# A change to a kernel

A Trainium2 kernel in raw Bass. Each change is traced through the code before it is run; then its result is given, and at the end why.

## The inputs

From the reference program:

~~~python
D_MODEL = 1024
BATCH = 1
SEQ = 512
DEPTH = 1
DEC_BATCH = 8
DEC_SEQ = 1
PAST_LEN = 4096
PAGE_SIZE = 128
N_META = 16
MLA_HEADS = 8
Q_LORA = 384
KV_LORA = 256
NOPE_DIM = 64
ROPE_DIM = 32
V_DIM = 64
ROPE_THETA = 10000.0
Q_BLOCK = 128
RET_HEADS = 4
RET_DK = 128
RET_DV = 128
RET_CHUNK = 128
D_FF = 2816
CONV_W = 3
LN_EPS = 1e-5
RMS_EPS = 1e-6
ALPHA = (2 * DEPTH) ** 0.25
BETA = (8 * DEPTH) ** -0.25
IN_SIZES = (Q_LORA, KV_LORA, ROPE_DIM, RET_HEADS * RET_DK, RET_HEADS * RET_DK, RET_HEADS * RET_DV, RET_HEADS * RET_DV, D_MODEL, D_MODEL)
N_IN = Q_LORA + KV_LORA + ROPE_DIM + 2 * RET_HEADS * RET_DK + 2 * RET_HEADS * RET_DV + 2 * D_MODEL
kernel_name = 'mla_retention_convffn_hybrid_step'
~~~

The reference program's inputs, by name, type and shape:

~~~text
x_prompt: float32 [1, 512, 1024]
x_sample: float32 [8, 1, 1024]
cache_kv_latent: float32 [1, 320, 128, 256]
cache_k_rope: float32 [1, 320, 128, 32]
state_retention: float32 [1, 8, 4, 128, 128]
state_ffn_conv: float32 [1, 8, 2, 2816]
page_table: int32 [8, 32]
meta_tokens: float32 [16, 1024]
ln0_g: float32 [1024]
ln0_b: float32 [1024]
w_in: float32 [1, 1024, 4768]
q_norm_g: float32 [1, 384]
kv_norm_g: float32 [1, 256]
w_uq: float32 [1, 384, 8, 96]
w_uk: float32 [1, 256, 8, 64]
w_uv: float32 [1, 256, 8, 64]
ret_gn_g: float32 [1, 512]
w_attn_out: float32 [1, 512, 1024]
w_ret_out: float32 [1, 512, 1024]
w_o: float32 [1, 1024, 1024]
ln1_g: float32 [1, 1024]
ln1_b: float32 [1, 1024]
w_ffn_in: float32 [1, 1024, 5632]
conv_w: float32 [1, 3, 2816]
conv_b: float32 [1, 2816]
w_ffn_out: float32 [1, 2816, 1024]
ln2_g: float32 [1, 1024]
ln2_b: float32 [1, 1024]
~~~

## The kernel

This version passes the check below. Parts that the changes do not touch are left out, as marked.

~~~python
from contextlib import ExitStack, contextmanager
import numpy as np
import concourse.bass as bass
from concourse import mybir
ALU = mybir.AluOpType
ACT = mybir.ActivationFunctionType
F32 = mybir.dt.float32
F32R = mybir.dt.float32r
I32 = mybir.dt.int32
AX = mybir.AxisListType.X
P = 128
D = 1024
KT = D // P
SEQ, META, DEC = 512, 16, 8
COLS = DEC + META + SEQ
# ... lines 16 to 18 left out
HEADS, NOPE, ROPE, VD = 8, 64, 32, 64
QD_ = NOPE + ROPE
QL, KVL = 384, 256
# ... lines 22 to 26 left out
NCH = 8
# ... lines 28 to 83 left out
class Count:
    def __init__(self, sem, step=1, start=0):
        self.sem, self.step, self.n, self.term, self.inside = sem, step, start, 0, False
    def add(self, k=1):
        assert not k or not Count.looping or self.inside, f"not declared in the loop: {self.sem}"
        self.n += k
    def after(self, k=1):
        self.add(k)
        assert self.n > 0, f"a wait against zero: {self.sem}"
        return self.term + self.n * self.step
    looping = False
@contextmanager
def loop(eng, count, per):
    with eng.Fori(0, count) as i:
        begun = {}
        for c, k in per.items():
            begun[c], c.term, c.inside = c.n, i * (k * c.step), True
        Count.looping = True
        yield i
        Count.looping = False
        bad = {str(c.sem): (c.n - begun[c], k) for c, k in per.items() if c.n - begun[c] != k}
        assert not bad, f"counts per iteration differ (found, declared): {bad}"
    for c, k in per.items():
        c.n += (count - 1) * k
        c.term, c.inside = 0, False
def build(nc, ins, outs):
    ctx = ExitStack()
    with ctx:
# ... lines 112 to 116 left out
        base = -(-nc.sbuf_base // 32) * 32
        top = [0]
        def fixed(name, shape, dt=F32):
            n = int(np.prod(shape[1:])) * 4
            t = nc.alloc_sbuf_tensor_at(name, shape, dt, offset=base + top[0])
            top[0] += -(-n // 32) * 32
            return t
        XH = fixed("x_hi", [P, KT, COLS], F32R)
        XL = fixed("x_lo", [P, KT, COLS], F32R)
# ... lines 126 to 129 left out
        AT = fixed("attn_T", [P, 4, COLS])
        BT = fixed("ret_T", [P, 4, COLS])
        TT = nc.alloc_sbuf_tensor_at("sum_T", [P, KT, COLS], F32, offset=base + ab_off)
        SQ = fixed("square_consts", [P, 5, P])
        SMALL = fixed("small_consts", [P, 66])
# ... lines 135 to 139 left out
        QS = fixed("q_sample", [P, HEADS, DEC])
# ... lines 141 to 147 left out
        IDX = fixed("page_rows", [P, DEC, NCH + 1], I32)
        IDB = fixed("page_rows_now", [P, 2, NCH + 1], I32)
        CN8 = fixed("latent_new_T", [P, 2, DEC])
        KR8 = fixed("rope_new_T", [P, DEC])
        arena = top[0]
        def at(name, off, shape, dt=F32):
            n = int(np.prod(shape[1:])) * 4
            assert arena + off + n <= nc.sbuf_usable_end - base, (name, arena + off + n, nc.sbuf_usable_end - base)
            assert off % 32 == 0, name
            return nc.alloc_sbuf_tensor_at(name, shape, dt, offset=base + arena + off)
        def plan(start, *items):
            got, off = [], start
            for name, shape, *dt in items:
                got.append(at(name, off, shape, *dt))
                off += -(-int(np.prod(shape[1:])) * 4 // 32) * 32
            return got, off
        IDENT, ONES, MEAN, CENTRE, CAUSAL = (SQ[:, j, :] for j in range(5))
        (XK, GB0), e0 = plan(0, ("x_tok", [P, NT, D]), ("ln0_gb", [P, 2, D]))
        e0 = max(e0, 32768)
        (VR, CN), _ = plan(e0 + 21760, ("vec_rows", [P, 2, P]), ("conv_rows", [16, 2, 1408]))
        (RR, HC, RQ, RK, RV, RG, SW, TP, RQD, KDEC, VTOK, KTOK0, VBLK, INT, IN0, RS, ST, OT, OC, OSQ,
         ORS), e1 = plan(
            e0, ("ret_rope", [P, 2, COLS]), ("ret_head", [P, RH, 2 * P + T0 + 8]), ("rq", [P, COLS]),
            ("rk", [P, COLS]), ("rv", [P, COLS]), ("rg", [P, COLS]), ("rot_swap", [P, COLS]),
            ("rot_tmp", [P, COLS]), ("rq_dec", [P, 4, P]), ("k_dec", [P, NT, P]), ("v_tok", [P, NT, P]),
            ("k_tok0", [P, P]), ("v_blocks", [P, DEC, P]), ("inner", [P, 4, P]), ("inner0", [P, T0]),
            ("states", [P, NT, P]), ("state_s", [P, DEC, P]), ("o_T", [P, COLS]), ("o_cent", [P, COLS]),
            ("o_sq", [P, COLS]), ("o_rstd", [P, COLS]))
        (CTOK, QN, CNT, MR, KRT, KRO, UQ, UK, TQ, QT, KTB, VB, UKT, SG), e2 = plan(
            32768, ("c_tok", [P, NT, KVL]), ("q_lat", [P, 3, COLS]), ("c_lat", [P, 2, COLS]),
            ("mla_rope", [P, COLS]), ("k_rope_T", [P, COLS]), ("k_rope_tok", [P, NT, ROPE]),
            ("w_uq", [P, 3, 2, P]), ("w_uk", [P, 2, P]), ("rope_tmp", [P, 2, COLS]), ("q_heads", [P, 2, COLS]),
            ("k_heads", [P, 2, COLS]), ("v_pair", [P, NT, P]), ("w_uk_T", [P, 2, 2, P]),
            ("gate_out", [P, 2, 2, COLS]))
        (QSQ, RIN), _ = plan(e2, ("lat_sq", [P, 3, COLS]), ("lat_rms", [P, COLS]))
        (EX, SD, PTS), e3 = plan(e2, ("probs", [P, 2, 528]), ("diag", [P, 2, P]), ("probs_T", [P, 2, NT, P]))
# ... lines 184 to 197 stand in the diff
            ("attn_lo", [P, 4, COLS], F32R), ("ret_hi", [P, 4, COLS], F32R), ("ret_lo", [P, 4, COLS], F32R),
            ("gated", [P, 2, 2, COLS]))
        GG = nc.alloc_sbuf_tensor_at("gates", [P, 2, 2, 2, COLS], F32, offset=base)
        YK = at("y_tok", 84000, [P, NT, D])
        assert e5 <= 84000
        GB1 = at("ln1_gb", 68608, [P, 2, D])
        NH = FFN_TILES[0]
        (FH, FL, AB, ACC, GL, HF), e6 = plan(
            0, ("ffn_hi", [P, NH, COLS], F32R), ("ffn_lo", [P, NH, COLS], F32R), ("a_rows", [P, 2, 2 + META + SEQ]),
            ("conv_acc", [P, 2, COLS]), ("gelu", [P, 2, COLS]), ("h_f32", [P, 2, COLS]))
        (GB2, CST), e7 = plan(e6, ("ln2_gb", [P, 2, D]), ("conv_out", [P, 3, P]))
        assert e7 <= 84000, e7
        assert KT * COLS * 4 == 2 * 4 * COLS * 4
        PS = ctx.enter_context(nc.psum_tensor("PS", [P, 8, 512], F32))
# ... lines 212 to 220 left out
        g_scr = nc.dram_tensor("gate_scratch", (2, KT, P, COLS), F32, kind="Internal").ap()
# ... lines 222 to 225 left out
        s_win = [sem(f"weights_landed{j}") for j in range(2)]
        s_whi, s_wsplit, s_done = sem("weights_hi"), sem("weights_split"), sem("slot_done")
        s_x = [sem(f"x_landed{t}") for t in range(NT)]
        names = ("consts_landed consts2_landed vectors_T_ready stats_ready std_ready x_gained x_scaled "
                 "x_normed ln_turned x_hi_ready x_split x_tok_stored swap_ready k_feat q_feat g_ready "
                 "head_done sn_ready state_landed state_stored inner_ready tok_ready ot_ready sq_ready "
                 "sd_ready final_state_stored lat_sq lat_sd lat_normed tok_out_ready out_stored "
# ... lines 233 to 239 stand in the diff
                 "back_taken gb_landed gain0_landed bias0_landed conv_first conv_acc gelu_done h_ready "
                 "h_hi cst_ready go_on rows_zeroed qrb_ready").split()
        for n in names:
            sem(n)
        s_pg = [[sem(f"pages_landed{j}_{c}") for c in range(NCH)] for j in range(2)]
        S = sems
        w_in = ins["w_in"][0].rearrange("(k p) n -> p k n", p=P)
# ... lines 247 to 264 left out
        def evac_cols(t):
            c0, r = tile_cols(t)
            return slice(c0, c0 + r), r
# ... lines 268 to 271 left out
        def _(sp):
# ... lines 273 to 276 left out
            def slot(par, parts, first=False):
                if not first:
# ... lines 279 to 281 left out
            def cols_slot(n, w, c0, c1, nk=8, k0=0, first=False):
                par = n % 2
                slot(par, [(RAW[:, par, 0:nk, 0:P], w[:, k0:k0 + nk, bass.ds(c0, P)]),
                           (RAW[:, par, 0:nk, P:2 * P], w[:, k0:k0 + nk, bass.ds(c1, P)])], first)
# ... lines 286 to 308 left out
            sp.dma_start(SMALL[:], consts["small"].ap()).then_inc(c2, 16)
# ... lines 310 to 443 left out
        def _(pool):
# ... lines 445 to 488 left out
            s_full, weighed = Count(S["s_full"]), Count(S["pv_chunk"])
            with loop(pool, 3, {chain: 2, s_full: 2, weighed: 2 * NCH}) as i:
                for par in range(2):
                    pool.wait_ge(s_full.sem, s_full.after())
# ... lines 493 to 506 left out
        def _(act):
            chain = Count(S["act_own_order"])
            landed = [Count(s_win[j], 16) for j in range(2)]
            reuse = Count(s_done)
            done = Count(s_done)
            fa = [Count(s_fa[p]) for p in range(4)]
            def hi(n, nk=8, first=False):
                par = n % 2
                act.wait_ge(landed[par].sem, landed[par].after(2))
                if not first:
                    act.wait_ge(reuse.sem, reuse.after())
                nc.scalar.activation(WH[:, par, 0:nk], RAW[:, par, 0:nk], ACT.Copy).then_inc(s_whi, 1)
# ... lines 519 to 528 left out
            def turned_hi(t):
# ... lines 530 to 532 left out
                nc.scalar.activation(XH[:, :, cols], PS[:, bank:bank + 2, :].rearrange(
                    "p a (k c) -> p (a k) c", c=P)[:, :, 0:r], ACT.Copy).then_inc(S["x_hi_ready"], 1)
# ... lines 535 to 559 left out
            def ret_head(prev, n_next):
# ... lines 561 to 567 left out
                nc.scalar.activation(two(RV[:]), pair(1), ACT.Copy).then_inc(s_free[1], 1)
# ... lines 569 to 593 left out
            nc.scalar.activation(two(QN[:, 0, :]), pair(0), ACT.Copy).then_inc(s_free[0], 1)
            act.wait_ge(done.sem, done.after())
            nc.scalar.activation(two(QN[:, 1, :]), pair(1), ACT.Copy).then_inc(s_free[1], 1)
            act.wait_ge(fa[0].sem, fa[0].after())
            nc.scalar.activation(two(QN[:, 2, :]), pair(0), ACT.Copy).then_inc(chain.sem, 1)
# ... lines 599 to 607 left out
            nc.scalar.activation(two(CNT[:, 0, :]), pair(0), ACT.Copy).then_inc(s_free[0], 1)
            act.wait_ge(done.sem, done.after())
            nc.scalar.activation(two(CNT[:, 1, :]), pair(1), ACT.Copy).then_inc(chain.sem, 1)
# ... lines 611 to 621 left out
            def gate(g, p):
                s, m, half = g // 4, (g // 2) % 2, g % 2
# ... lines 624 to 629 left out
                ins_ = nc.scalar.activation(SG[:, s, m, half * HALF:(half + 1) * HALF], PS[:, half, 0:HALF],
                                            ACT.Tanh, scale=0.5)
                ins_.then_inc(S[f"gate_free{half}"], 1)
# ... lines 633 to 643 left out
            def probs_back(s):
# ... lines 645 to 647 left out
                if t:
                    nc.scalar.activation(PTS[:, hh, 1:t + 1, :].rearrange("p k c -> p (k c)"),
                                         head_space(hh, P, t * P), ACT.Copy)
                nc.scalar.activation(PTS[0:META, hh, 0, 0:r], head_space(hh, 0, r, META), ACT.Copy
                                     ).then_inc(S["probs_back"], 1)
            def hi_quarter(n, q):
                par, k = n % 2, slice(2 * q, 2 * q + 2)
                if q == 0:
                    act.wait_ge(landed[par].sem, landed[par].after(2))
                    act.wait_ge(reuse.sem, reuse.after())
                last = nc.scalar.activation(WH[:, par, k], RAW[:, par, k], ACT.Copy)
# ... lines 659 to 672 left out
                    if s and s + 1 < 2 * NT:
                        exps(s + 1)
                    if 2 <= s < 6:
                        hi_quarter(N_GATE, s - 2)
            with loop(act, 4, {landed[0]: 2, landed[1]: 2, reuse: 2, done: 2, gate_full: 6, stored[0]: 1,
                               stored[1]: 1, nmax: 2 * NT, probs_turned: 2 * NT, turn_free: 4}) as p:
                gate_pair(p)
# ... lines 680 to 700 stand in the diff
                                     PS[:, bank, :], ACT.Copy).then_inc(S["rope_back"], 1)
# ... lines 702 to 718 stand in the diff
            rope_back(0, 1, 5)
            sample_act(0, False)
            with loop(act, 3, {ct: 8, scored: 8, shifted: 2, rope_t: 4}):
# ... lines 722 to 727 stand in the diff
            nc.scalar.activation(AH[:], AT[:], ACT.Copy).then_inc(S["ab_hi"], 1)
            nc.scalar.activation(BH[:], BT[:], ACT.Copy).then_inc(S["ab_hi"], 1)
            m_added = Count(S["m_added"])
            def merge(jj, nk_next0, nk_next1):
                act.wait_ge(done.sem, done.after())
                hi(N_MERGE + 2, nk_next0)
                act.wait_ge(done.sem, done.after())
                hi(N_MERGE + 3, nk_next1)
                act.wait_ge(m_added.sem, m_added.after())
                nc.scalar.activation(MH[:, bass.ds(jj * 2, 2), :], GW[:, 0], ACT.Copy, scale=0.5
                                     ).then_inc(S["m_hi"], 1)
            with loop(act, 3, {landed[0]: 2, landed[1]: 2, reuse: 2, done: 2, m_added: 1}) as jj:
                merge(jj, 4, 4)
            merge(3, 8, 8)
            def out_pair(jj):
                act.wait_ge(fa[0].sem, fa[0].after())
                nc.scalar.activation(two(TT[:, bass.ds(jj * 4, 1), :].rearrange("p a c -> p (a c)")), pair(0),
                                     ACT.Copy).then_inc(s_free[0], 1)
                act.wait_ge(done.sem, done.after())
                nc.scalar.activation(two(TT[:, bass.ds(jj * 4 + 1, 1), :].rearrange("p a c -> p (a c)")), pair(1),
                                     ACT.Copy).then_inc(s_free[1], 1)
                hi(N_O)
                act.wait_ge(fa[2].sem, fa[2].after())
                nc.scalar.activation(two(TT[:, bass.ds(jj * 4 + 2, 1), :].rearrange("p a c -> p (a c)")), pair(2),
                                     ACT.Copy).then_inc(s_free[2], 1)
                act.wait_ge(done.sem, done.after())
                nc.scalar.activation(two(TT[:, bass.ds(jj * 4 + 3, 1), :].rearrange("p a c -> p (a c)")), pair(3),
                                     ACT.Copy).then_inc(s_free[3], 1)
                hi(N_O + 1)
            with loop(act, 2, {landed[0]: 2, landed[1]: 2, reuse: 2, done: 2, fa[0]: 1, fa[2]: 1}) as jj:
# ... lines 758 to 761 left out
            def conv_start(m, f):
# ... lines 763 to 766 left out
                nc.scalar.activation(AB[:, m, 2:2 + HALF - DEC], PS[:, 2 * m, DEC:HALF], ACT.Copy)
                nc.scalar.activation(AB[:, m, 2 + HALF - DEC:], PS[:, 2 * m + 1, 0:HALF], ACT.Copy).then_inc(chain.sem, 1)
                chain.add()
                nc.scalar.activation(CSP[:, bass.ds(f, 1), :].rearrange("p a c -> p (a c)"),
                                     PS[:, 2 * m + 1, HALF - 2:HALF], ACT.Copy)
                nc.scalar.activation(css(f), PS[:, 2 * m, 0:DEC].rearrange("p (k r) -> p k r", k=2),
                                     ACT.Copy).then_inc(s_free[m], 1)
# ... lines 774 to 779 left out
            for part, nf in enumerate(FFN_TILES):
                f0 = sum(FFN_TILES[:part])
                def ffn_in_pair(i, next_a, next_b):
# ... lines 783 to 788 left out
                    for m in range(2):
                        act.wait_ge(h_ready.sem, h_ready.after())
                        nc.scalar.activation(FH[:, bass.ds(i * 2 + m, 1), :].rearrange("p a c -> p (a c)"), HF[:, m],
                                             ACT.Copy).then_inc(S["h_hi"], 1)
# ... lines 793 to 802 left out
                def out_cols(jj, hi_a, hi_b):
                    act.wait_ge(done.sem, done.after())
                    hi_a()
                    if not last:
                        act.wait_ge(fa[0].sem, fa[0].after())
                        nc.scalar.activation(two(TT[:, bass.ds(jj * 2, 1), :].rearrange("p a c -> p (a c)")), pair(0),
                                             ACT.Copy).then_inc(s_free[0], 1)
                    act.wait_ge(done.sem, done.after())
                    if not last:
                        nc.scalar.activation(two(TT[:, bass.ds(jj * 2 + 1, 1), :].rearrange("p a c -> p (a c)")),
                                             pair(1), ACT.Copy).then_inc(s_free[1], 1)
                    hi_b()
                per = {landed[0]: 2, landed[1]: 2, reuse: 2, done: 2}
# ... lines 816 to 826 left out
        def _(dve):
# ... lines 828 to 892 left out
            def rotate(dst, scale, s_out):
# ... lines 894 to 897 left out
                V.tensor_tensor(dst, dst, TP[:], ALU.add).then_inc(s_out, 1)
# ... lines 899 to 901 left out
            def outputs_back(h):
                dve.wait_ge(fd[3].sem, fd[3].after())
                V.tensor_copy(OT[:, DEC:T0], PS[:, 7, DEC:T0])
                V.tensor_copy(OT[:, T0:], PS[:, 6, :])
                dve.wait_ge(fd[2].sem, fd[2].after())
                dve.wait_ge(state_landed.sem, state_landed.after())
                V.scalar_tensor_tensor(ST[:].rearrange("p (a b) v -> p a (b v)", a=2),
                                       ST[:].rearrange("p (a b) v -> p a (b v)", a=2), head_const(h, C_G1, 1),
                                       PS[:, 4:6, :], ALU.mult, ALU.add).then_inc(S["sn_ready"], 1)
# ... lines 911 to 972 left out
            V.tensor_scalar(IDX[:, :, NCH], PTI[:], 4.0, SMALL[:, 24:25], ALU.mult, ALU.add).then_inc(chain.sem, 1)
# ... lines 974 to 991 left out
            for j in range(2):
                V.tensor_tensor(KTB[R0, j, :], TQ[R0, 0, :], TQ[R0, 1, :], ALU.add).then_inc(chain.sem, 1)
# ... lines 994 to 996 left out
            V.tensor_tensor(KRT[0:32, :], TQ[R0, 0, :], TQ[R0, 1, :], ALU.add).then_inc(s_free[1], 1)
# ... lines 998 to 1017 left out
            V.tensor_copy(CN8[:], CNT[:, :, 0:DEC]).then_inc(S["lat_normed"], 1)
# ... lines 1019 to 1028 left out
            def maxima(s):
# ... lines 1030 to 1033 left out
                if t:
                    V.tensor_tensor(head_space(hh, n, P), head_space(hh, n, P), CAUSAL, ALU.add).then_inc(chain.sem, 1)
                else:
                    V.tensor_tensor(head_space(hh, 0, META, r), head_space(hh, 0, META, r), SMALL[0:r, 0:META], ALU.add
# ... lines 1038 to 1050 left out
            def attn_pair(p):
                for hh in range(2):
# ... lines 1053 to 1055 left out
                    V.tensor_tensor(QT[R0, hh, :], TQ[R0, 0, :], TQ[R0, 1, :], ALU.add).then_inc(chain.sem, 1)
                    chain.add()
# ... lines 1058 to 1069 left out
                for ct in range(2):
                    last = V.tensor_copy(QAB[:, ct, :, bass.ds(p * 2, 2)].rearrange("p b h -> p h b"),
                                         PS[:, 6, 16 * ct:16 * ct + 16].rearrange("p (h b) -> p h b", h=2))
# ... lines 1073 to 1086 left out
            with loop(dve, 4, {whi: 2, chain: 4 + 2 * NT * 2, fd[1]: 2, fd[2]: 2, fd[3]: 2, proj: 1,
                               scores: 2 * NT, expd: 2 * NT}) as p:
                attn_pair(p)
            lo(N_MERGE + 1, 4)
            attn_done = Count(S["attn_done"], start=1)
            dve.wait_ge(attn_done.sem, attn_done.after(4))
            V.memset(QRB[:], 0.0).then_inc(chain.sem, 1)
            dve.wait_ge(chain.sem, chain.after())
            for g in range(4):
                V.tensor_copy(QRB[32 * g:32 * g + 32, :, g, :],
                              QS[R0, :, :].rearrange("p h b -> p b h")).then_inc(chain.sem, 1)
                chain.add()
            V.memset(SCB[:, :, 32, :], NEG)
            V.memset(PB[:, :, 33:36, :], 0.0).then_inc(S["olat_ready"], 1)
# ... lines 1101 to 1119 stand in the diff
                V.tensor_copy(SCB[:, par, 0:32, :].rearrange("p k h -> p (k h)"), PS[:, 6, 0:256])
                V.tensor_scalar(SCB[0:DEC, par, 32, :], PS[0:DEC, 6, 256:264], SMALL[0:DEC, bass.ds(b + 16, 1)], None,
                                ALU.add).then_inc(S["s_bank_free"], 1)
                dve.wait_ge(bank_free.sem, bank_free.after())
                V.reduce_max(SSM[:, par, 0:8], SCB[:, par].rearrange("p k h -> p h k"), AX).then_inc(S["mx_ready"], 1)
            def max_rows(par):
                dve.wait_ge(mxt.sem, mxt.after())
                V.reduce_max(SSM[0:8, par, 8:9], PS[0:8, 7, 0:P], AX).then_inc(chain.sem, 1)
                dve.wait_ge(chain.sem, chain.after())
                V.tensor_scalar(SSM[0:8, par, 16:24], IDENT[0:8, 0:8], SSM[0:8, par, 8:9], None, ALU.mult
                                ).then_inc(S["dg_ready"], 1)
            def shift(par):
                dve.wait_ge(mxs.sem, mxs.after())
                V.tensor_tensor(SCB[:, par], SCB[:, par],
                                PS[:, 7, P:P + 8].unsqueeze(1).to_broadcast([P, 33, 8]), ALU.subtract
                                ).then_inc(S["shifted"], 1)
            def sum_rows(par):
                dve.wait_ge(exp_s.sem, exp_s.after())
                V.reduce_sum(SSM[:, par, 24:32], PB[:, par, 0:33].rearrange("p k h -> p h k"), AX).then_inc(S["sum_ready"], 1)
            def inv_sum(par):
                dve.wait_ge(sums.sem, sums.after())
                V.reciprocal(SSM[:, par, 32:40], PS[:, 7, P + 8:P + 16]).then_inc(S["rs_ready"], 1)
                V.memset(SCB[:, par, 32, :], NEG).then_inc(chain.sem, 1)
                dve.wait_ge(chain.sem, chain.after())
            def latent_out(par, b):
                dve.wait_ge(lat_turned.sem, lat_turned.after())
                V.tensor_tensor(OL[:, :, :, bass.ds(b, 1)].rearrange("p a h b -> p a (h b)"),
                                PS[:, 7, 144:160].rearrange("p (a h) -> p a h", a=2),
                                SSM[:, par, 32:40].unsqueeze(1).to_broadcast([P, 2, 8]), ALU.mult
                                ).then_inc(S["olat_ready"], 1)
# ... lines 1150 to 1183 stand in the diff
            inv_sum(1)
            outputs_back()
            latent_out(1, DEC - 1)
            a_full = Count(S["a_s_full"])
            dve.wait_ge(a_full.sem, a_full.after())
            for hh in range(2):
                last = V.tensor_copy(AT[64 * hh:64 * hh + 64, :, 0:DEC],
# ... lines 1191 to 1199 left out
            def merge(jj, nk):
# ... lines 1201 to 1204 left out
                V.scalar_tensor_tensor(two(GW[:, 0, 0]), two(GG[:, jj % 2, 0, 0]), 1.0, pair(0), ALU.add, ALU.mult
                                       ).then_inc(s_free[0], 1)
                dve.wait_ge(done.sem, done.after())
                V.scalar_tensor_tensor(two(GW[:, 0, 1]), two(GG[:, jj % 2, 0, 1]), 1.0, pair(1), ALU.add, ALU.mult
# ... lines 1209 to 1211 left out
                V.scalar_tensor_tensor(two(GW[:, 1, 0]), two(GG[:, jj % 2, 1, 0]), 1.0, pair(2), ALU.add, ALU.mult
                                       ).then_inc(s_free[2], 1)
                dve.wait_ge(done.sem, done.after())
                V.scalar_tensor_tensor(two(GW[:, 1, 1]), two(GG[:, jj % 2, 1, 1]), 1.0, pair(3), ALU.add,
                                       ALU.mult).then_inc(chain.sem, 1)
                dve.wait_ge(chain.sem, chain.after())
                V.tensor_tensor(GW[:, 0], GW[:, 0], GW[:, 1], ALU.add).then_inc(S["m_added"], 1)
# ... lines 1219 to 1230 left out
            def residual(t):
# ... lines 1232 to 1235 left out
                V.scalar_tensor_tensor(y, y, ALPHA, PS[0:r, 2 * p:2 * p + 2, :], ALU.mult, ALU.add
# ... lines 1237 to 1249 left out
            first, gelu, h_hi = Count(S["conv_first"]), Count(S["gelu_done"]), Count(S["h_hi"])
            def conv(m, f):
                dve.wait_ge(first.sem, first.after())
                V.scalar_tensor_tensor(ACC[:, m, DEC:], AB[:, m, 1:1 + META + SEQ],
                                       CV[:, bass.ds(f + FT, 1)], ACC[:, m, DEC:], ALU.mult, ALU.add).then_inc(chain.sem, 1)
                chain.add()
                V.scalar_tensor_tensor(
                    ACC[:, m, 0:DEC], PV[:, bass.ds(f, 1), 1:2 * DEC:2].rearrange("p a c -> p (a c)"),
                    CV[:, bass.ds(f + FT, 1)], ACC[:, m, 0:DEC], ALU.mult, ALU.add).then_inc(chain.sem, 1)
# ... lines 1259 to 1261 left out
                V.scalar_tensor_tensor(
                    ACC[:, m, 0:DEC].rearrange("p (k r) -> p k r", k=2), css(f), CV[:, bass.ds(f + 2 * FT, 1)],
                    ACC[:, m, 0:DEC].rearrange("p (k r) -> p k r", k=2), ALU.mult, ALU.add).then_inc(S["conv_acc"], 1)
            for part, nf in enumerate(FFN_TILES):
# ... lines 1266 to 1292 left out
                def out_cols(jj, lo_a, lo_b):
                    lo_a()
                    if last_part:
                        tt = TT[:, bass.ds(jj * 2, 2), :]
                        for m in range(2):
# ... lines 1298 to 1302 left out
                            V.tensor_tensor(two(t_), two(t_), pair(m), ALU.add).then_inc(s_free[m], 1)
                    lo_b()
                per = {whi: 2}
# ... lines 1306 to 1324 left out
        def _(pe):
# ... lines 1326 to 1372 left out
            T.transpose(PS[:, 1, 0:4 * FT], VR[0:4 * FT, 1, :], IDENT[0:4 * FT, 0:4 * FT]).then_inc(s_fd[0], 1)
# ... lines 1374 to 1414 left out
            def ret_head(prev):
# ... lines 1416 to 1447 left out
                T.transpose(PS[0:T0, 6, P:2 * P], RV[:, 0:T0], IDENT).then_inc(s_fd[3], 1)
# ... lines 1449 to 1499 left out
            T.transpose(PS[0:T0, 7, P:P + ROPE], KRT[0:ROPE, 0:T0], IDENT[0:ROPE, 0:ROPE]).then_inc(s_fd[3], 1)
# ... lines 1501 to 1507 left out
            def gate(g, k_range=range(8)):
                half = g % 2
                if 0 in k_range:
                    if g % 4 == 0:
                        pe.wait_ge(split.sem, split.after())
                    pe.wait_ge(gate_free[half].sem, gate_free[half].after())
# ... lines 1514 to 1543 left out
            def weigh(t):
                r = tile_cols(t)[1]
                for k in range(t + 1):
                    w = P if k else META
                    for hh in range(2):
                        rows_ = slice(64 * hh, 64 * hh + 64)
                        out = PS[rows_, 2, P * (t - 1):P * t] if t else PS[rows_, 3, 0:T0]
                        last = T.matmul(out, VB[0:w, k, rows_], PTS[0:w, hh, k, 0:r], start=k == 0, stop=k == t,
                                        skip_group_check=True)
                return last
            def attn_pair(p):
# ... lines 1555 to 1572 left out
                for hh in range(2):
                    for k in range(2):
                        last = T.transpose(PS[0:NOPE, 6, (2 * hh + k) * P:(2 * hh + k + 1) * P],
                                           UK[:, k, hh * NOPE:(hh + 1) * NOPE], IDENT)
# ... lines 1577 to 1605 left out
            with loop(pe, 4, {head_w: 7, free[2]: 3, free[3]: 3, split: 2, gate_free[0]: 4, gate_free[1]: 4, uk_T: 1,
# ... lines 1607 to 1613 left out
            pages = [[Count(s_pg[j][c], 16) for c in range(NCH)] for j in range(2)]
            rope_p = [Count(S[f"rope_pages{j}"], 16) for j in range(2)]
            ct_a, ct_d, bank_free = Count(S["ct_act"]), Count(S["ct_dve"]), Count(S["s_bank_free"])
            mx, dg, sums, rs = Count(S["mx_ready"]), Count(S["dg_ready"]), Count(S["sum_ready"]), Count(S["rs_ready"])
            olat = Count(S["olat_ready"])
            qrb = Count(S["qrb_ready"])
            pe.wait_ge(qrb.sem, qrb.after())
            def turn_rope(par, half, bank):
                if half == 0:
                    pe.wait_ge(rope_p[par].sem, rope_p[par].after())
                for c in range(4):
                    last = T.transpose(PS[:, bank, P * c:P * (c + 1)],
                                       PGR[:, par, 16 * half + 4 * c:16 * half + 4 * c + 4, :].rearrange("p r d -> p (r d)"),
                                       IDENT)
                last.then_inc(S["rope_turned"], 1)
            def turn_chunk(par, c, reuse=True):
                pe.wait_ge(pages[par][c].sem, pages[par][c].after())
                back = ct_d if c % 2 else ct_a
                if reuse:
                    pe.wait_ge(back.sem, back.after())
                for ct in range(2):
                    for r in range(4):
# ... lines 1636 to 1662 stand in the diff
                pe.wait_ge(mx.sem, mx.after())
                T.transpose(PS[0:8, 7, 0:P], SSM[:, par, 0:8], IDENT).then_inc(S["mx_turned"], 1)
            def max_spread(par):
                pe.wait_ge(dg.sem, dg.after())
                T.matmul(PS[:, 7, P:P + 8], ONES[0:8, :], SSM[0:8, par, 16:24], start=True, stop=True
                         ).then_inc(S["mx_spread"], 1)
            def sum_spread(par):
                pe.wait_ge(sums.sem, sums.after())
                T.matmul(PS[:, 7, P + 8:P + 16], ONES, SSM[:, par, 24:32], start=True, stop=True
                         ).then_inc(S["sum_spread"], 1)
            def latent_turn():
                pe.wait_ge(o_parts.sem, o_parts.after())
                for ct in range(2):
                    last = T.matmul(PS[:, 7, 144 + 8 * ct:152 + 8 * ct], OPART[:, ct * P:(ct + 1) * P],
                                    SMALL[:, 58:58 + HEADS], start=True, stop=True)
                last.then_inc(S["lat_turned"], 1)
            def weigh_chunk(par, c):
                if c == 0:
                    pe.wait_ge(exp_s.sem, exp_s.after())
                    pe.wait_ge(rs.sem, rs.after())
                for r in range(4):
                    k = 4 * c + r
                    last = T.matmul(PS[32 * r:32 * r + 32, 7, 256:256 + KVL],
                                    PB[:, par, k:k + 4, :].rearrange("p k h -> p (k h)"), PGC[:, par, k, :],
                                    start=c == 0, stop=False, skip_group_check=True)
                last.then_inc(S["pv_chunk"], 1)
# ... lines 1689 to 1746 stand in the diff
            turn_rope(0, 0, 4)
# ... lines 1748 to 1760 stand in the diff
            sum_spread(1)
            for c in range(NCH):
                weigh_chunk(1, c)
            latent_turn()
            pe.wait_ge(olat.sem, olat.after())
            for p in range(4):
                for ct in range(2):
                    last = T.matmul(PS[:, 7, 16 * p:16 * p + 16], UV[:, ct, p * P:(p + 1) * P],
                                    OL[:, ct, 2 * p:2 * p + 2, :].rearrange("p h b -> p (h b)"),
                                    start=ct == 0, stop=ct == 1)
# ... lines 1771 to 1776 left out
            def merge(first=False):
# ... lines 1778 to 1784 left out
                if first:
# ... lines 1786 to 1791 left out
            with loop(pe, 3, {split: 2, free[0]: 1, free[1]: 1, free[2]: 1, m_added: 1}):
# ... lines 1793 to 1883 left out
~~~

## The check

Each version is built for the chip and then run in the instruction-level simulator with its race detector on. The run must end, and the outputs must be finite and agree with the reference within bounds. A version can fail by a data race, a semaphore race, a deadlock, NaN or inf, wrong values, a read of memory that it has not written, or a refusal by the build. The simulator fills memory that was never written with NaN and refuses most reads of bytes that still belong to an earlier tile. The race detector takes semaphore waits and drains, with what follows from them, as order. Queue order serves between TensorE's matmuls and transposes, except in the row-tile case below; on another engine it does not order a compute instruction's write after an earlier compute instruction's read, whatever the distance. It also counts as data races, when nothing orders them, two engines on one PSUM bank and 32-partition quadrant, reads included; two matmuls from different row tiles of one tiling mode into one bank and quadrant; and two Pool instructions in which different Q7 cores both read or both write the same 16 partitions, the cores being counted from each operand's start partition. A wait on an engine's compute instruction covers its earlier compute instructions. Most reads of SBUF or PSUM bytes last written under another tensor's name are refused, padding included.

## Change 1, to the kernel above

~~~diff
--- before.py
+++ after.py
@@ -184,14 +184,14 @@
         (PGC,), _ = plan(0, ("pages_c", [P, 2, NPAGES, KVL]))
         (CTX, QAB, UV), _ = plan(e3, ("c_tok0", [T0, KVL]), ("q_abs", [P, 2, DEC, HEADS]), ("w_uv", [P, 2, 512]))
         assert PGC.shape[2] * KVL * 4 == 32768
-        (PGR, SCB, PB, QRB, SSM, OL, SPART, OPART, QNW, QRW), e4 = plan(
+        (PGR, SCB, PB, QRB, SSM, OL, SPART, OPART, QNW, QRW, RTT), e4 = plan(
             65536, ("pages_r", [P, 2, NPAGES, ROPE]),
             ("scores", [P, 2, 33, HEADS]), ("p_sample", [P, 2, 36, HEADS]),
             ("q_rope_blocks", [P, DEC, 4, HEADS]), ("sm", [P, 2, 40]), ("o_lat", [P, 2, HEADS, DEC]),
-            ("score_parts", [P, 2, 512]), ("out_parts", [P, KVL]), ("q_now", [P, 2, 2, 32]), ("q_rope_now", [P, 2, 32]))
-        CT = nc.alloc_sbuf_tensor_at("pages_T", [P, 4, 2, 512], F32, offset=base)
-        RTT = nc.alloc_sbuf_tensor_at("rope_T", [P, 2, NCH, P], F32, offset=base + 4 * 2 * 512 * 4)
-        assert (4 * 2 * 512 + 2 * NCH * P) * 4 <= 2 * KT * COLS * 4
+            ("score_parts", [P, 2, P]), ("out_parts", [P, KVL]), ("q_now", [P, 2, 2, 4, 32]), ("q_rope_now", [P, 2, 32]),
+            ("rope_T", [P, 2, NCH, P]))
+        CT = nc.alloc_sbuf_tensor_at("pages_T", [P, NCH, 2, 512], F32, offset=base)
+        assert NCH * 2 * 512 * 4 <= 2 * KT * COLS * 4
         assert e4 <= e3
         (MH, ML, AH, AL, BH, BL, GW), e5 = plan(
             0, ("m_hi", [P, KT, COLS], F32R), ("m_lo", [P, KT, COLS], F32R), ("attn_hi", [P, 4, COLS], F32R),
@@ -233,7 +233,7 @@
                  "head_w_landed proj_done q_heads_ready uk_T_ready scores_full nmax_ready exp_ready "
                  "probs_ready probs_turned probs_back attn_done gate_full gate_stored0 gate_stored1 "
                  "kr_landed idx_in gate_free0 gate_free1 idx_ready rope_pages0 rope_pages1 rope_turned "
-                 "rope_back chunk_turned odd_turned ct_act ct_dve pair_scored q_staged parts_back "
+                 "rope_back chunk_turned odd_turned ct_act ct_dve half_scored q_staged parts_back "
                  "o_parts lat_turned s_full s_bank_free mx_ready mx_turned dg_ready "
                  "mx_spread shifted exp_s sum_ready sum_spread rs_ready pv_chunk pv_full olat_ready "
                  "a_s_full a_done ab_hi ab_split gates_back0 gates_back1 m_added m_hi m_split y_back "
@@ -680,21 +680,19 @@
             for j in range(2):
                 act.wait_ge(stored[j].sem, stored[j].after(1))
             hi(N_MERGE + 1, 4)
-            ct, scored, shifted = Count(S["chunk_turned"]), Count(S["pair_scored"]), Count(S["shifted"])
+            ct, scored, shifted = Count(S["chunk_turned"]), Count(S["half_scored"]), Count(S["shifted"])
             rope_t = Count(S["rope_turned"])
-            def even_back(c, reuse=0):
+            def even_back(c):
                 act.wait_ge(ct.sem, ct.after())
-                if reuse:
-                    act.wait_ge(scored.sem, scored.after(reuse))
-                nc.scalar.activation(CT[:, c % 4].rearrange("p a b -> p (a b)"),
+                nc.scalar.activation(CT[:, c].rearrange("p a b -> p (a b)"),
                                      PS[:, 0:2, :].rearrange("p a b -> p (a b)"), ACT.Copy
                                      ).then_inc(S["ct_act"], 1)
             def exp_sample(par):
                 act.wait_ge(shifted.sem, shifted.after())
                 nc.scalar.activation(PB[:, par, 0:33], SCB[:, par], ACT.Exp, scale=SCALE).then_inc(S["exp_s"], 1)
             def parts_back(a):
-                act.wait_ge(scored.sem, scored.after())
-                nc.scalar.activation(SPART[:, a, :], PS[:, 4 + a, :], ACT.Copy).then_inc(S["parts_back"], 1)
+                act.wait_ge(scored.sem, scored.after(2))
+                nc.scalar.activation(SPART[:, a, :], PS[:, 4 + a, 0:P], ACT.Copy).then_inc(S["parts_back"], 1)
             def rope_back(par, half, bank):
                 act.wait_ge(rope_t.sem, rope_t.after())
                 nc.scalar.activation(RTT[:, par, 4 * half:4 * half + 4, :].rearrange("p c s -> p (c s)"),
@@ -702,17 +700,15 @@
             def sample_act(par, prev=True, more=True):
                 even_back(2)
                 if prev:
+                    parts_back(1)
+                even_back(4)
+                if prev:
                     exp_sample(1 - par)
-                even_back(4, 1)
+                even_back(6)
                 parts_back(0)
-                even_back(6)
                 if more:
+                    even_back(0)
                     rope_back(1 - par, 0, 4)
-                    even_back(0, 1)
-                else:
-                    scored.add()
-                parts_back(1)
-                if more:
                     rope_back(1 - par, 1, 4)
             even_back(0)
             rope_back(0, 0, 4)
@@ -722,6 +718,7 @@
                 for par in range(2):
                     sample_act(1 - par)
             sample_act(1, True, False)
+            parts_back(1)
             exp_sample(1)
             a_done = Count(S["a_done"])
             act.wait_ge(a_done.sem, a_done.after())
@@ -1101,19 +1098,21 @@
             V.memset(QNW[:], 0.0).then_inc(S["qrb_ready"], 1)
             qrb = Count(S["qrb_ready"])
             dve.wait_ge(qrb.sem, qrb.after())
-            ct_o, s_full, scored = Count(S["odd_turned"]), Count(S["s_full"]), Count(S["pair_scored"])
+            ct_o, s_full, scored = Count(S["odd_turned"]), Count(S["s_full"]), Count(S["half_scored"])
             bank_free, mxt, mxs = Count(S["s_bank_free"]), Count(S["mx_turned"]), Count(S["mx_spread"])
             exp_s, sums, pv_full = Count(S["exp_s"]), Count(S["sum_spread"]), Count(S["pv_full"])
             lat_turned = Count(S["lat_turned"])
             def stage_query(par, b):
-                V.tensor_copy(QNW[:, par, :, 0:HEADS], QAB[:, :, bass.ds(b, 1), :].rearrange("p a b h -> p a (b h)"))
+                for r in range(4):
+                    V.tensor_copy(QNW[:, par, :, r, HEADS * r:HEADS * (r + 1)],
+                                  QAB[:, :, bass.ds(b, 1), :].rearrange("p a b h -> p a (b h)"))
                 V.tensor_copy(QRW[:, par, :], QRB[:, bass.ds(b, 1), :, :].rearrange("p b g h -> p (b g h)")
                               ).then_inc(S["q_staged"], 1)
-            def odd_back(c, reuse=True):
+            def odd_back(c, wait=1):
                 dve.wait_ge(ct_o.sem, ct_o.after())
-                if reuse:
-                    dve.wait_ge(scored.sem, scored.after())
-                V.tensor_copy(CT[:, c % 4].rearrange("p a b -> p (a b)"),
+                if wait:
+                    dve.wait_ge(scored.sem, scored.after(wait))
+                V.tensor_copy(CT[:, c].rearrange("p a b -> p (a b)"),
                               PS[:, 2:4, :].rearrange("p a b -> p (a b)")).then_inc(S["ct_dve"], 1)
             def scores_back(par, b):
                 dve.wait_ge(s_full.sem, s_full.after())
@@ -1150,34 +1149,38 @@
             def outputs_back():
                 dve.wait_ge(pv_full.sem, pv_full.after())
                 V.tensor_copy(OPART[:], PS[:, 7, 256:256 + KVL]).then_inc(S["o_parts"], 1)
-            def sample_dve(par, b, prev=True, more=True, first=False):
+            def sample_dve(par, b, prev=True, more=True, older=True):
+                if prev and older:
+                    outputs_back()
+                odd_back(3, 0)
+                if prev:
+                    if older:
+                        latent_out(par, b - 2)
+                    scores_back(1 - par, b - 1)
+                odd_back(5, 2 if prev else 0)
                 if prev:
                     max_rows(1 - par)
-                odd_back(3, not first)
-                if prev:
                     shift(1 - par)
+                odd_back(7, 0)
+                if prev:
                     sum_rows(1 - par)
-                odd_back(5)
-                if prev:
                     inv_sum(1 - par)
                 if more:
                     stage_query(1 - par, b + 1)
-                odd_back(7)
-                if more:
-                    odd_back(1)
-                if prev:
-                    outputs_back()
-                scores_back(par, b)
-                if prev:
-                    latent_out(1 - par, b - 1)
+                    odd_back(1, 2)
             stage_query(0, 0)
-            odd_back(1, False)
-            sample_dve(0, 0, prev=False, first=True)
-            with loop(dve, 3, {chain: 4, ct_o: 8, scored: 8, mxt: 2, mxs: 2, exp_s: 2, sums: 2, s_full: 2,
+            odd_back(1, 0)
+            sample_dve(0, 0, prev=False)
+            sample_dve(1, 1, older=False)
+            with loop(dve, 2, {chain: 4, ct_o: 8, scored: 8, mxt: 2, mxs: 2, exp_s: 2, sums: 2, s_full: 2,
                                bank_free: 2, pv_full: 2, lat_turned: 2}) as i:
                 for par in range(2):
-                    sample_dve(1 - par, i * 2 + (1 + par))
+                    sample_dve(par, i * 2 + (2 + par))
+            sample_dve(0, DEC - 2)
             sample_dve(1, DEC - 1, more=False)
+            outputs_back()
+            latent_out(0, DEC - 2)
+            scores_back(1, DEC - 1)
             max_rows(1)
             shift(1)
             sum_rows(1)
@@ -1636,27 +1639,26 @@
                         last = T.transpose(PS[:, 2 * (c % 2) + ct, P * r:P * (r + 1)],
                                            PGC[:, par, 4 * c + r, ct * P:(ct + 1) * P], IDENT)
                 last.then_inc(S["odd_turned" if c % 2 else "chunk_turned"], 1)
-            def score_pair(par, p):
-                two_chunks = slice(2 * (p % 2), 2 * (p % 2) + 2)
-                for ct in range(2):
-                    for r in range(4):
-                        last = T.matmul(PS[32 * r:32 * r + 32, 4 + p // 2, 256 * (p % 2):256 * (p % 2) + 256
-                                           ].rearrange("p (a b) -> p a b", a=2),
-                                        QNW[:, par, ct, :], CT[:, two_chunks, ct, P * r:P * (r + 1)],
-                                        start=ct == 0, stop=ct == 1, skip_group_check=True)
-                last.then_inc(S["pair_scored"], 1)
-            def score_rope(par, c):
-                T.matmul(PS[:, 6, 32 * c:32 * c + 32], RTT[:, par, c, :], QRW[:, par, :], start=c == 0, stop=False,
-                         skip_group_check=True)
-            def add_parts(a):
+            def score_half(par, a, half):
+                for r in range(2 * half, 2 * half + 2):
+                    for ct in range(2):
+                        for g in range(4):
+                            last = T.matmul(PS[32 * g:32 * g + 32, 4 + a, 0:P], QNW[:, par, ct, r, :],
+                                            CT[:, 4 * a + g, ct, P * r:P * (r + 1)], start=r == 0 and ct == 0, stop=False,
+                                            skip_group_check=True)
+                if half:
+                    for g in range(4):
+                        last = T.matmul(PS[32 * g:32 * g + 32, 4 + a, 0:P], QRW[:, par, :], RTT[:, par, 4 * a + g, :],
+                                        start=False, stop=True, skip_group_check=True)
+                last.then_inc(S["half_scored"], 1)
+            def turn_parts(a):
                 pe.wait_ge(parts.sem, parts.after())
-                for c in range(4):
-                    T.matmul(PS[:, 6, 32 * (4 * a + c):32 * (4 * a + c) + 32], SPART[:, a, P * c:P * (c + 1)],
-                             SMALL[:, 26:58], start=False, stop=a == 1 and c == 3, skip_group_check=True)
+                T.transpose(PS[:, 6, P * a:P * (a + 1)], SPART[:, a, :], IDENT)
             def score_new(par):
                 out = PS[0:DEC, 6, 256:264]
                 for ct in range(2):
-                    T.matmul(out, CN8[:, ct, :], QNW[:, par, ct, 0:HEADS], start=False, stop=False, skip_group_check=True)
+                    T.matmul(out, CN8[:, ct, :], QNW[:, par, ct, 0, 0:HEADS], start=ct == 0, stop=False,
+                             skip_group_check=True)
                 T.matmul(out, KR8[:], QRW[:, par, 0:HEADS], start=False, stop=True, skip_group_check=True
                          ).then_inc(S["s_full"], 1)
             def max_turn(par):
@@ -1689,58 +1691,53 @@
                 if c == NCH - 1:
                     T.matmul(PS[0:HEADS, 7, 256:256 + KVL], PB[0:DEC, par, 32, :], CTX[0:DEC, :], start=False, stop=True,
                              skip_group_check=True).then_inc(S["pv_full"], 1)
-            def sample(par, prev=True, more=True):
+            def sample(par, prev=True, more=True, older=True):
                 turn_chunk(par, 2)
+                if prev and older:
+                    latent_turn()
                 turn_chunk(par, 3)
                 if prev:
-                    pe.wait_ge(olat.sem, olat.after())
-                    max_turn(1 - par)
+                    score_half(1 - par, 1, 1)
+                turn_chunk(par, 4)
+                if prev:
+                    turn_parts(1)
+                    score_new(1 - par)
+                turn_chunk(par, 5)
                 pe.wait_ge(q_staged.sem, q_staged.after())
                 pe.wait_ge(rope_back.sem, rope_back.after(1 if prev else 2))
-                score_pair(par, 0)
+                score_half(par, 0, 0)
+                if prev:
+                    if older:
+                        pe.wait_ge(olat.sem, olat.after())
+                    max_turn(1 - par)
+                turn_chunk(par, 6)
                 if prev:
                     max_spread(1 - par)
-                turn_chunk(par, 4)
-                turn_chunk(par, 5)
-                score_pair(par, 1)
+                turn_chunk(par, 7)
+                score_half(par, 0, 1)
                 if prev:
                     sum_spread(1 - par)
-                    pe.wait_ge(bank_free.sem, bank_free.after())
-                for c in range(4):
-                    score_rope(par, c)
-                if prev:
-                    for c in range(2):
-                        weigh_chunk(1 - par, c)
-                turn_chunk(par, 6)
-                turn_chunk(par, 7)
-                score_pair(par, 2)
-                for c in range(4, 6):
-                    score_rope(par, c)
-                add_parts(0)
-                if more:
-                    turn_rope(1 - par, 0, 4)
-                if prev:
-                    for c in range(2, 5):
+                    for c in range(4):
                         weigh_chunk(1 - par, c)
                 if more:
                     turn_chunk(1 - par, 0)
+                    if prev:
+                        pe.wait_ge(bank_free.sem, bank_free.after())
+                    turn_parts(0)
                     turn_chunk(1 - par, 1)
+                    turn_rope(1 - par, 0, 4)
                 else:
+                    pe.wait_ge(bank_free.sem, bank_free.after())
+                    turn_parts(0)
                     pe.wait_ge(ct_a.sem, ct_a.after())
                     pe.wait_ge(ct_d.sem, ct_d.after())
-                score_pair(par, 3)
-                for c in range(6, NCH):
-                    score_rope(par, c)
-                if prev:
-                    for c in range(5, NCH):
+                score_half(par, 1, 0)
+                if prev:
+                    for c in range(4, NCH):
                         weigh_chunk(1 - par, c)
                 if more:
                     pe.wait_ge(rope_back.sem, rope_back.after())
                     turn_rope(1 - par, 1, 4)
-                add_parts(1)
-                score_new(par)
-                if prev:
-                    latent_turn()
             rope_back, q_staged, parts = Count(S["rope_back"]), Count(S["q_staged"]), Count(S["parts_back"])
             o_parts, exp_s = Count(S["o_parts"]), Count(S["exp_s"])
             turn_chunk(0, 0, False)
@@ -1748,13 +1745,19 @@
             turn_rope(0, 1, 5)
             turn_chunk(0, 1, False)
             sample(0, prev=False)
+            sample(1, older=False)
             per = {ct_a: 8, ct_d: 8, bank_free: 2, mx: 2, dg: 2, sums: 2, rs: 2, olat: 2,
                    rope_p[0]: 1, rope_p[1]: 1, rope_back: 4, q_staged: 2, parts: 4, o_parts: 2, exp_s: 2}
             per.update({pages[j][c]: 1 for j in range(2) for c in range(NCH)})
-            with loop(pe, 3, per):
+            with loop(pe, 2, per):
                 for par in range(2):
-                    sample(1 - par)
+                    sample(par)
+            sample(0)
             sample(1, more=False)
+            latent_turn()
+            score_half(1, 1, 1)
+            turn_parts(1)
+            score_new(1)
             pe.wait_ge(olat.sem, olat.after())
             max_turn(1)
             max_spread(1)
~~~

### Trace

1. The hunks in order.
   - SBUF plan: `RTT` moves into the plan, `SPART` shrinks, `QNW` grows to [P,2,2,4,32], and `CT` grows to 8 chunks at `base`.
   - Names: `pair_scored` becomes `half_scored`.
   - ACT: `even_back` loses its reuse wait, `parts_back` waits for two halves, `sample_act` is reordered, and a final `parts_back(1)` is added.
   - DVE: `stage_query` writes four blocks, and `odd_back`, `sample_dve` and the calls change; `older` is new.
   - PE scoring: `score_half` and `turn_parts` use banks 4, 5 and 6; `score_new` starts its own group.
   - PE `sample`: the order changes, `olat` is waited for only when `older`, and the loop runs 2 trips with two samples before it.

2. Space. From 65536: 8192+2112+2304+1024+320+512+1024+1024+2048+256+8192 = 27008, so e4 = 92544. From 32768, with COLS 536 and NT 5, the first plan adds 50912, giving e2 = 83680. `EX`, `SD` and `PTS` add 4224+1024+5120, giving e3 = 94048. `assert e4 <= e3` holds. `CT` takes 32768 of 34304 bytes, so that assert holds too.

3. Does `RTT`, now at 84352 to 92544, overwrite live `EX`, `SD` or `PTS`? Its first writer is ACT in `rope_back(0, 0, 4)`, after `act.wait_ge(rope_t.sem, ...)`. That wait is on PE transposes issued after all attention matmuls, and PE waited `qrb` from DVE before them. Those waits close the overlap for PE and DVE users.

4. Layout. `score_half` puts `PGC` index k = 4(4a+g)+r, head h at partition 32g+8r+h. After `turn_parts` it sits in column 128a+32g+8r+h = 8k+h, which `scores_back` reads as "(k h)". `QRW` as stationary gives row 8r+h with token columns, the same layout. `QNW` is zeroed whole, and only the diagonal blocks are rewritten. The values agree.

5. PSUM accumulation. The start is at r=0, ct=0 in each quadrant of bank 4+a. Between the halves of bank 4 only banks 0-3 and 7 are written. Between the halves of bank 5 come `turn_rope` to bank 4, and banks 0-3 and 7. The Trainium skill's PSUM page says that a start clears bits only in its own bank and quadrants, so neither sum is lost. In bank 6 the `score_new` start clears bits after finished transposes and leaves their data.

6. Is `CT` overwritten before it is read, with `even_back` having no reuse wait? Chunks 0 and 2 are written after `parts_back(0)`, which waits half_scored 2 (then 6, 10 and so on). Chunks 4 and 6 follow `parts_back(1)`, at 4, 8 and so on. On DVE, `odd_back(1, 2)` reaches 2 before chunks 1 and 3, and `odd_back(5, 2)` reaches 4 before chunks 5 and 7. PE reads chunks 0-3 only after `turn_chunk` 4 and 5 waited for copies 2 and 3. It reads chunks 4-7 after waits for copies 6 and 7. Both directions close.

7. Bank reuse. `turn_rope(..., 4)` follows `turn_parts(0)`, which waits for ACT's read of bank 4. `score_half(par,1,0)` follows the `parts` wait for bank 5. `turn_parts(0)` waits `bank_free`: sample 1 waits 1, sample 7 waits 7, each matching the previous `scores_back`. `SPART` rewrites wait for halves issued later than its transposes.

8. Could the order lock up? In sample 2, ACT's `exp_sample` needs `shift`, which needs `max_spread`. PE's `max_spread` follows `turn_chunk` 6, needing `even_back(4)`, which is before `exp_sample`. DVE's `odd_back(5, 2)` needs `score_half(.,1,1)`, issued before chunk 5 is turned. `sum_rows` follows `odd_back(7)`, whose chunk is turned before `sum_spread`. Page chunks 0-3 are weighed before chunks 0 and 1 of that buffer are turned again. No cycle appears in the printed lines.

9. Loop counts. ACT has ct 8, scored 8, shifted 2, rope_t 4. DVE has scored 2+2 per sample, so 8. PE has parts 4, q_staged 2, rope_back 4, olat 2. The assertions hold.

10. Staging. `stage_query(1 - par, b + 1)` follows this sample's `scores_back`, which waited `s_full`. That covers the last PE reads of the same `QNW` and `QRW` half.

11. `olat_ready` values. DVE first signals `V.memset(PB[:, :, 33:36, :], 0.0).then_inc(S["olat_ready"], 1)`, value 1. Then `latent_out` for b=0..7 brings 2 to 9. In the passing code PE waits in samples 1 to 7 (1..7), before `max_turn(1)` (8), and before the output matmuls (9), which matches. Now sample 1 has `older=False` and skips its wait. The loop takes 4 waits, `sample(0)` one and `sample(1, more=False)` one, which makes 6. The wait before the last `max_turn(1)` asks 7, and the final one asks 8. The `Count` still starts at 0, and the memset still increments.

12. Do the earlier short waits matter? Sample 2 waits olat 1, which the memset already gave. However, `max_turn` also waits `mx_ready` from `scores_back`, which DVE issues after `latent_out(par, b - 2)`. That wait covers the bank 7 read, so these places are closed. The same holds for the wait of 7.

13. The final wait asks 8, reached by `latent_out(0, DEC - 2)`. PE has issued the last `latent_turn()`, and DVE's `latent_out(1, DEC - 1)` waits `lat_turned` for it before reading bank 7 and writing `OL[..., 7]`. PE passes its wait at once and runs `T.matmul(PS[:, 7, 16 * p:...], UV..., OL[:, ct, 2 * p:2 * p + 2, :] ...)`. It reads column b=7 of `OL` while DVE has yet to write it, and writes bank 7 while DVE reads it. Between `latent_turn()` and these matmuls no other wait is printed. The accesses are unordered on SBUF and on one PSUM bank.

14. Weighing. The rest of the pipeline closes. The fault is the count one short after `older=False` removed a wait but the memset increment stayed, and it holds on every schedule. The early `OL` read may also meet bytes that still belong to an older tile, but the forecast is a report of a data race between PE and DVE over `OL` and bank 7.

Verdict before the run: it fails with a data race (chance of passing: 4 in 100).

### Result

The version failed with a data race.

~~~text
PsumBankConflict: PSUM bank conflict (core 0): DVE READ(PS) and the earlier PE WRITE(PS) both use PSUM bank 7, partitions 0-31, and nothing orders them: the earlier instruction is PE instruction #4013 and engine DVE is only synchronized with PE instructions through #4005.
Prior Instruction I-6095 :  PE Matmult out=[dt.float32@PS_set+3632:[[4096, 128], [1, 16]]] in=[dt.float32@o_lat_129_set+112:[[128, 128], [1, 16]], dt.float32@w_uv_123_set+896:[[1024, 128], [1, 128]]] start_tensor_calc=False stop_tensor_calc=True tile_size=(128, 128) tile_position=(0, 0)  update:S[a_s_full]++1
Current Instruction I-2789 : DVE TensorTensor wait:S[lat_turned]>=8 out=[dt.float32@o_lat_129_set+7:[[128, 128], [8, 16]]] in=[dt.float32@PS_set+3728:[[4096, 128], [1, 16]], dt.float32@sm_128_set+72:[[80, 128], [0, 2], [1, 8]]] op=AluOpType.mult  update:S[olat_ready]++1
~~~

## Trying a fix

Steps 11 and 13 found this: I-6095 is the last output matmul, #4013, and I-2789 is `latent_out(1, DEC - 1)`, ordered only through #4005, eight matmuls earlier. The repair can count the memset's increment; `start=1` on `olat` lifts every wait, the final one to 9.

~~~diff
--- before.py
+++ after.py
@@ -1619,5 +1619,5 @@
             ct_a, ct_d, bank_free = Count(S["ct_act"]), Count(S["ct_dve"]), Count(S["s_bank_free"])
             mx, dg, sums, rs = Count(S["mx_ready"]), Count(S["dg_ready"]), Count(S["sum_ready"]), Count(S["rs_ready"])
-            olat = Count(S["olat_ready"])
+            olat = Count(S["olat_ready"], start=1)
             qrb = Count(S["qrb_ready"])
             pe.wait_ge(qrb.sem, qrb.after())
~~~

PE now waits for 2 to 7 in samples 2 to 7, 8 before the last `max_turn(1)` and 9 before the output matmuls. The first seven are reached before the `scores_back` that `mx_ready` already requires; 9 needs only `latent_turn()`, issued earlier, so no cycle arises. Loop counts stay 2 per trip. In sample 1 `mx_ready` and `rs_ready` come after the memset. The remaining risk is a later fault in left-out lines. Chance of passing: 91 in 100.

The patched version passed the check.

The pass confirms that counting the initial increment orders the last DVE read and `OL` write before the output matmuls; the patched version was not run on a chip. It cures the fault and keeps the change. The waits of 2 to 8 are also one stricter, but `mx_ready` already required those `latent_out` calls, so they add no order.

## Why change 1 failed

A wait for at least a count orders a read after its last producer only if the value it asks for cannot be reached without that producer's increment or one that covers it, such as that of a later compute instruction of the same engine; the count here includes the memset's increment. Before the change PE's nine waits matched the nine increments, so the final wait covered `latent_out(1, DEC - 1)`. The rule on one bank and quadrant is in the check's text.

A chip could be harmed: the Trainium skill's PSUM page says such an overlap raises an error and can give wrong reads. Column 7 of `OL` could also be read too early (not run).

The trace in hindsight. The forecast was right, and by the reported cause. Steps 11 and 13 decided it and hold. The recount of step 2 gives 27008, 92544 and 94048, and the half counts of step 6 are 2, 4 and 6. The patched version differs only in the start of PE's `olat` count, so its pass settles steps 4 to 10 for the checker, including the `even_back` writes without a reuse wait of their own and the bank 6 start. Step 2 used NT, COLS and the page count, partly from left-out lines, and step 3 leaned on attention lines that are only partly printed. The extra doubt in step 14 about bytes of an older tile in `OL` was not reported by the run; the repaired count removes the early read as well.

To carry over. When a change drops one wait on a counted semaphore, recount all increments against all waits, any initial credit included, and check that the last wait still asks for the last producer's value, or that something else orders the read after that producer. A surplus of one can stay harmless where another semaphore covers the read and fail only at the final consumer.
